# A change to a kernel

A Trainium2 kernel in raw Bass. Each change is traced through the code before it is run; then its result is given, and at the end why.

## The inputs

From the reference program:

~~~python
D_MODEL = 1024
BATCH = 1
SEQ = 256
DEPTH = 1
CHUNK = 64
D_MIX = D_MODEL
GM_GROUPS = 8
GM_GROUP_DIM = 64
GM_WIDTH = GM_GROUPS * GM_GROUP_DIM
GM_BLOCK = 128
DN_HEADS = 4
DN_HEAD_DIM = 128
DN_WIDTH = DN_HEADS * DN_HEAD_DIM
DN_CONV = 4
D_IN = 2 * GM_WIDTH + 4 * DN_WIDTH + 2 * DN_HEADS
D_FF = 2816
EPS = 1e-6
DEPTH_2 = 2
HEAD_DIM = 64
FOX_HEADS = 8
FOX_WIDTH = FOX_HEADS * HEAD_DIM
POOL_GROUPS = 4
POOL_WINDOWS = (2, 4, 8, 16)
POOL_WIDTH = D_MODEL - FOX_WIDTH
POOL_GROUP_DIM = POOL_WIDTH // POOL_GROUPS
Q_BLOCK = 128
IN_COLS = 4 * FOX_WIDTH + FOX_HEADS + POOL_WIDTH
SPLITS = (FOX_WIDTH, 2 * FOX_WIDTH, 3 * FOX_WIDTH, 4 * FOX_WIDTH, 4 * FOX_WIDTH + FOX_HEADS)
RWKV_HEADS = D_MODEL // HEAD_DIM
DECAY_LORA = 64
AAA_LORA = 64
MV_LORA = 32
GATE_LORA = 160
D_FF_2 = -(-(8 * D_MODEL) // (3 * 256)) * 256
RMS_EPS = 1e-6
GN_EPS = 64e-5
N_EVEN = (DEPTH_2 + 1) // 2
N_ODD = DEPTH_2 // 2
_drawn_inputs = setup_inputs
def setup_inputs(seed=0):
    out = dict(first_inputs(seed))
    for name, value in second_inputs(seed + 1).items():
        if name != "x":
            out[name + "_2"] = value
    return out
def setup_inputs(seed=0):
    import zlib
    import numpy as np
    out = dict(_drawn_inputs(seed))
    spreads = {}
    factors = {'gm_ln_b': 6.432,
     'hy_q_gain_2': 4.054,
     'hy_k_gain_2': 4.273,
     'rw_k_k_2': 6.054,
     'rw_ln_b_2': 6.831}
    for name, (base, spread) in spreads.items():
        noise = np.random.default_rng([zlib.crc32(name.encode()), seed]).standard_normal(out[name].shape)
        drawn = base * np.exp(spread * noise) if base else spread * noise
        out[name] = __import__('jax').numpy.asarray(drawn.astype(out[name].dtype))
    for name, factor in factors.items():
        out[name] = (out[name] * factor).astype(out[name].dtype)
    return out
~~~

## The kernel

This version passes the check below. Parts that the changes do not touch are left out, as marked.

~~~python
import itertools
from contextlib import ExitStack
import numpy as np
import concourse.bass as bass
from concourse import mybir
P = 128
TOK = 256
TT = TOK // P
D = 1024
KT = D // P
FF = 2816
GROUPS = FF // 256
# ... lines 13 to 77 left out
def shape_constants():
# ... lines 79 to 100 left out
    cols, at = [], {}
    n = 0
    for name, m in parts.items():
        at[name] = n
        cols.append(np.asarray(m).astype(np.float32))
# ... lines 106 to 109 left out
    cols.append(np.zeros((P, P), np.float32))
    cols.append(np.where(i > j, np.float32(-1e30), np.float32(0)).astype(np.float32))
# ... lines 112 to 115 left out
    cols.append(np.broadcast_to(pool, (P, 64)))
    n += 64
    at["restart"] = n
    cols.append(np.broadcast_to((np.arange(TOK) % 64 != 0).astype(np.float32), (P, TOK)))
    n += TOK
    return np.ascontiguousarray(np.concatenate(cols, 1)), at
# ... lines 122 to 143 left out
def build(nc, stream, consts, vectors, x_in, rows, kept_x, out):
# ... lines 145 to 159 left out
    with ctx:
# ... lines 161 to 174 left out
        MORE_AT = H_AT + 2 * KT * TOK
# ... lines 176 to 183 left out
        psum = ctx.enter_context(nc.psum_tensor("psum", [P, 8, 512], F32))
# ... lines 185 to 204 left out
        S = {}
        def s(name):
            if name not in S:
                S[name] = sem(name)
            return S[name]
# ... lines 210 to 228 left out
        def high(eng, c, i=None):
# ... lines 230 to 261 left out
        def ffn_tile(slot, bank, k, j):
            w = (slice(None), slot, slice(k * 256 + j * P, k * 256 + j * P + P))
            nc.tensor.matmul(psum[:, bank, :].rearrange("p (a n) -> p a n", a=2), whi[w], f_both[:, :, k, :], start=k == 0, stop=False,
                             skip_group_check=True)
            return nc.tensor.matmul(psum[:, bank, 0:TOK], wlo[w], f_hi[:, k, :], start=False, stop=k == KT - 1, skip_group_check=True)
        def idle_products(count):
            for _ in range(count):
                nc.tensor.matmul(psum[:, 7, 0:256], idle[:, 0:P], idle, start=True, stop=True)
        def ffn_columns(slot, banks, wait=None):
# ... lines 271 to 276 left out
        def columns_out(slot, bank, hi=hhi, lo=hlo, halves=(0, 1), wait=None):
            for j in halves:
                for k in range(KT):
# ... lines 280 to 282 left out
                    mm = three_passes(psum[:, bank, j * 256:(j + 1) * 256], whi[w], wlo[w], hi[:, k, :], lo[:, k, :],
                                      True, k == 0, k == KT - 1)
            return mm
        def idle_constants(count, bank):
            for _ in range(count):
                nc.tensor.matmul(psum[:, bank, 0:256], const("ident"), con[:, 0:256], start=True, stop=True)
        def tokens_out(slot, bank, hi=hhi, lo=hlo, n=256, halves=(0, 1), order=range(KT), wait=None, between=None):
            for m in halves:
                for k in order:
# ... lines 292 to 297 left out
                    mm = three_passes(psum[:, bank, m * 256:m * 256 + n], whi[w], wlo[w], hi[t], lo[t],
                                      False, k == order[0], k == order[-1])
            return mm
        def quarter_out(slot, bank, part, tokens):
            j = part // 2
            out = psum[:, bank, j * 256:(j + 1) * 256]
# ... lines 304 to 330 left out
        def mean_squares(eng, n, stage):
# ... lines 332 to 334 left out
            for i, part in enumerate(pieces(stage)):
                eng.wait_ge(x_ready, 4 * (stage - 1) + i + 1)
                for m, cols in part:
                    nc.scalar.activation(junk[:, m, cols], x[:, m, cols], ACT.Square, scale=1.0 / 32,
# ... lines 339 to 344 left out
        def scaled_rows(eng, n):
# ... lines 346 to 349 left out
            nc.vector.reciprocal(stat[:, 4:6], stat[:, 2:4]).then_inc(S["rms_scale"], 1)
            eng.wait_ge(S["rms_scale"], scale_at[n] + 2)
            nc.vector.tensor_scalar(xn[:, 0, :], x[:, 0, :], stat[:, 4:5], None, ALU.mult).then_inc(S["rows_scaled"], 1)
        def halves_scalar(eng, n, stage, gain, h=hhi, amid=None):
            base = 4 * (stage - 1)
            def square(i, ready, to):
                m, half = HALVES[i]
                cols = slice(half * 512, half * 512 + 512)
                eng.wait_ge(x_ready, ready + i + 1)
                nc.scalar.activation(junk[:, m, cols], x[:, m, cols], ACT.Square, scale=1.0 / 32,
# ... lines 360 to 365 left out
            def root(count):
                eng.wait_ge(S["rms_scale"], scale_at[n] + count)
                nc.scalar.activation(stat[:, 2:4], stat[:, 0:2], ACT.Sqrt, bias=stat[:, 63:64]).then_inc(S["rms_root"], 1)
            rms = STAGES[stage - 1][0] == "rms"
            first = base - 4 if rms else base
            nc.scalar.activation(stat[:, 40 + n:41 + n], stat[:, 63:64], ACT.Sqrt)
            eng.wait_ge(S["rms_scale"], scale_at[n])
            square(0, first, 16)
            square(1, first, 16)
# ... lines 375 to 377 left out
            square(2, first, 16)
            square(3, first, 16)
# ... lines 380 to 400 left out
        def halves_vector(eng, n, stage, gain, R):
# ... lines 402 to 407 left out
            def inverse_root(step, squares, at, to):
# ... lines 409 to 412 left out
                nc.vector.reciprocal(stat[:, to:to + 2], stat[:, 2:4]).then_inc(S["rms_scale"], 1)
# ... lines 414 to 439 left out
        def scale_row(eng, n, R, bank):
            eng.wait_ge(s("r_spread"), spread_at[n])
            nc.vector.tensor_copy(R, psum[:, bank, 0:TOK]).then_inc(S["rms_scale"], 1)
            eng.wait_ge(S["rms_scale"], scale_at[n + 1])
        spread_at = {n_: n_ + 1 if n_ < 5 else n_ for n_ in norm_of.values()}
        def over_tokens(R):
            return R.rearrange("p (a n) -> p a n", a=1).broadcast_to((P, 2, TOK))
# ... lines 447 to 453 left out
        def first_plain_tiles(eng, name, n, h, tiles, spread=None):
            c, b = CH[name], proj_bank(name)
# ... lines 456 to 475 left out
        def right_half(eng, c, g, which, i=None, f=0):
# ... lines 477 to 481 left out
        def pieces_scalar(eng, n, stage, highs):
# ... lines 483 to 510 left out
            else:
                eng.wait_ge(S["x_loaded"], 16)
                for c in range(2):
                    for j in range(4):
# ... lines 515 to 520 left out
                        cols = slice(j * 512, j * 512 + 512)
                        nc.scalar.activation(whi[:, c, cols], raw[:, c, cols], ACT.Copy).then_inc(s("first_high"), 1)
# ... lines 523 to 533 left out
        def pieces_vector(eng, n, stage, factor):
# ... lines 535 to 541 left out
            def first_low(c, j):
                cols = slice(j * 512, j * 512 + 512)
                eng.wait_ge(s("first_high"), 4 * c + j + 1)
                nc.vector.tensor_tensor(wlo[:, c, cols], raw[:, c, cols], whi[:, c, cols].bitcast(F32), ALU.subtract)\
# ... lines 546 to 570 left out
            nc.vector.reciprocal(stat[:, 4:6], stat[:, 2:4]).then_inc(S["rms_scale"], 1)
# ... lines 572 to 594 left out
        def spread_scale(eng, n, bank):
            eng.wait_ge(s("masks_loaded"), 16)
            eng.wait_ge(S["rms_scale"], scale_at[n + 1] - 1)
            nc.tensor.matmul(psum[:, bank, 0:TOK], const("ones"), diagonal.rearrange("p m t -> p (m t)"), start=True, stop=True)\
# ... lines 599 to 719 left out
        def ffn_vector(eng, f, n, next_lows=None):
# ... lines 721 to 765 left out
        def four(m):
            return m.rearrange("p (a n) -> p a n", a=1).broadcast_to((P, 4, m.shape[1]))
# ... lines 768 to 773 left out
        bank_read = {6: s("bank_read6"), 7: s("bank_read7")}
        PROJ = {}
        for name_ in names:
            if name_[0] in ("w_in", "hy_w_in", "rw") and name_ != FOX_NARROW:
                PROJ[name_] = len(PROJ)
        def proj_bank(name):
            return 6 + PROJ[name] % 2
        def plain_loaded(eng, c):
            eng.wait_ge(raw_loaded[c % RAW], 16 * (c // RAW + 1))
        def plain_columns(slot, bank, h, wait=None, parts=range(4)):
            for part in parts:
                j = part // 2
                for k in range(4 * (part % 2), 4 * (part % 2) + 4):
                    if wait and j == 0:
                        wait(k)
                    mm = nc.tensor.matmul(psum[:, bank, j * 256:(j + 1) * 256], raw[:, slot, k * 256 + j * P:k * 256 + j * P + P],
                                          h[:, k, :], start=k == 0, stop=k == KT - 1)
            return mm
        def plain_tokens(slot, bank, h, wait=None, n=256, parts=range(4), between=None):
            for part in parts:
                m = part // 2
                for k in range(4 * (part % 2), 4 * (part % 2) + 4):
# ... lines 796 to 799 left out
                    mm = nc.tensor.matmul(psum[:, bank, m * 256:m * 256 + n], h[:, k, m * P:m * P + P],
                                          raw[:, slot, k * 256:k * 256 + n], start=k == 0, stop=k == KT - 1)
            return mm
        def project(eng, name, form, **kw):
            c, q = CH[name], PROJ[name]
# ... lines 805 to 808 left out
            if q >= 2:
                eng.wait_ge(bank_read[6 + q % 2], q // 2)
            form(c % RAW if c in PLAIN else c % SPLIT, 6 + q % 2, **kw).then_inc(chunk_used, 1)
        def quarter(eng, name, form, part, h):
            c, q = CH[name], PROJ[name]
            if part == 0:
                plain_loaded(eng, c)
                if q >= 2:
                    eng.wait_ge(bank_read[6 + q % 2], q // 2)
# ... lines 818 to 822 left out
        def read(ins, name):
            return ins.then_inc(bank_read[proj_bank(name)], 1)
# ... lines 825 to 828 left out
        def tokens_out_late(slot, bank, order, late, wait):
            for tiles in ([k for k in order if k not in late], late):
                for m in range(TT):
                    for k in tiles:
# ... lines 833 to 835 left out
                        mm = three_passes(psum[:, bank, m * 256:m * 256 + 256], whi[w], wlo[w], hhi[t], hlo[t],
                                          False, (k, m) == (order[0], 0), k == order[-1], skip=True)
            return mm
        def out_tensor(eng, kind, ready, order, n, stage, late=()):
            for j in range(4):
                c = CH[(kind, 0, j)]
                eng.wait_ge(low_made, LOWS[c])
                if j < 2:
                    eng.wait_ge(bank_read[6 + j], sum(1 for n_, q_ in PROJ.items() if USE[CH[n_]] < USE[c] and q_ % 2 == j))
# ... lines 845 to 854 left out
        hs = area(MORE_AT, KT, TOK)
# ... lines 856 to 895 left out
        W_IN = lambda j: ("w_in", 0, j)
# ... lines 897 to 902 left out
        GATE_ROWS = proj_bank(W_IN(12))
        gates = psum[:, GATE_ROWS, 256:272].rearrange("p (m k) -> p m k", m=2)
        gate_y = Rm[0:8, 0:2, :].rearrange("p a n -> p (a n)")
        def mix1_scalar(eng, highs, st):
# ... lines 907 to 923 left out
            def silu(order, j):
# ... lines 925 to 927 left out
                else:
                    eng.wait_ge(bank_read[proj_bank(W_IN(j))], PROJ[W_IN(j)] // 2 + 1)
# ... lines 930 to 949 left out
            nc.scalar.activation(hhi[:, :, :], hs, ACT.Copy).then_inc(s("m1_sp_high"), 1)
# ... lines 951 to 961 left out
            def gelu(j, to):
                projected(eng, W_IN(j))
                read(nc.scalar.activation(to, bank2(proj_bank(W_IN(j))), ACT.Gelu_apprx_tanh), W_IN(j))
# ... lines 965 to 972 left out
            def gate(j):
                projected(eng, W_IN(j))
                at, made = (j - 10) * 256, bank2(proj_bank(W_IN(j)))
                nc.scalar.activation(zg[:, :, at:at + P], made[:, :, 0:P], ACT.Silu)
                for c in range(2):
                    ins = nc.scalar.activation(zg[rows_of(c, 1), :, at + P:at + 2 * P], made[half_rows(c), :, P:2 * P], ACT.Silu)
# ... lines 979 to 1008 left out
        def mix1_vector(eng, st):
# ... lines 1010 to 1012 left out
            steps = Steps(eng, "dve_step")
            nc.vector.memset(cin[:, :, 0:3], 0.0).then_inc(s("m1_pads_low"), 1)
            scale_row(eng, n, R_mix, 4)
            for k in range(KT):
                nc.vector.scalar_tensor_tensor(out=hs[:, k, :], in0=bank2(k // 2)[:, k % 2, :], scalar=vec[:, gain + k:gain + k + 1],
# ... lines 1018 to 1022 left out
            read(nc.vector.tensor_tensor(cin[:, :, 3:259], bank2(proj_bank(W_IN(6))), over_tokens(R_mix), ALU.mult), W_IN(6))
# ... lines 1024 to 1029 left out
            steps(nc.vector.tensor_tensor(mh(ba_y), gates[:, :, 4:8],
                                          alog[:, 4:8].rearrange("p (a h) -> p a h", a=1).broadcast_to((P, 2, 4)), ALU.add))
            nc.vector.tensor_scalar(spl, ba_y, 0.0, None, ALU.max).then_inc(s("m1_y"), 1)
            tap = lambda k, t: vec[:, VEC_AT["conv"] + 12 * k + t:VEC_AT["conv"] + 12 * k + t + 1]
            def first_conv():
                eng.wait_ge(bank_read[6], 1)
# ... lines 1036 to 1045 left out
            def conv(j):
                projected(eng, W_IN(j))
                src = bank2(proj_bank(W_IN(j)))
# ... lines 1049 to 1064 left out
            nc.vector.scalar_tensor_tensor(out=mh(ba_g), in0=mh(spl), scalar=-1.0,
                                           in1=ealog.rearrange("p (a h) -> p a h", a=1).broadcast_to((P, 2, 4)),
                                           op0=ALU.mult, op1=ALU.mult).then_inc(s("m1_g"), 1)
            eng.wait_ge(s("m1_g"), 1)
            over = lambda v, w: v.rearrange("p (h a) -> p h a", a=1).broadcast_to((P, v.shape[1], w))
            nc.vector.tensor_scalar(ngB, over(ba_g, 64), -1.0, None, ALU.mult).then_inc(s("m1_ngB"), 1)
            conv(7)
            over8 = lambda name: const(name, 64).rearrange("p (a n) -> p a n", a=1).broadcast_to((P, 8, 64))
# ... lines 1073 to 1076 left out
            eng.wait_ge(bank_read[proj_bank(W_IN(12))], 1)
            steps(nc.vector.reciprocal(k_inv, k_sq))
# ... lines 1079 to 1115 left out
            nc.vector.tensor_tensor(hlo[:, :, :], hs, hhi[:, :, :].bitcast(F32), ALU.subtract).then_inc(s("m1_pads_low"), 1)
# ... lines 1117 to 1129 left out
            def chunk(c, after_r=None, after_w=None):
# ... lines 1131 to 1163 left out
                for p in range(2):
                    r = rows_of(c, p)
                    made, to = of_parity(psum[r, 3, :], p), of_parity(Om[r, m, :], p)
                    if c:
                        nc.vector.tensor_tensor(to, made, of_parity(OQ[r, :, :].rearrange("p h d -> p (h d)"), p), ALU.add)\
                            .then_inc(s("m1_o"), 1)
                    else:
                        nc.vector.tensor_copy(to, made).then_inc(s("m1_o"), 1)
# ... lines 1172 to 1174 left out
            for j in (2, 3):
                eng.wait_ge(bank_read[proj_bank(W_IN(j))], PROJ[W_IN(j)] // 2 + 1)
# ... lines 1177 to 1180 left out
            def layer_normed():
                eng.wait_ge(s("m1_lnroot"), 1)
                steps(nc.vector.reciprocal(lnr[:, 2:4], lnr[:, 0:2]))
# ... lines 1184 to 1187 left out
                for k, op in enumerate((ALU.mult, ALU.add)):
                    ins = nc.vector.tensor_tensor(va, va, lnp[:, k:k + 1, :].broadcast_to((P, 2, 512)), op)
# ... lines 1190 to 1193 left out
            def gate_gains():
                for j in (10, 11):
                    eng.wait_ge(bank_read[proj_bank(W_IN(j))], PROJ[W_IN(j)] // 2 + 1)
                nc.vector.tensor_tensor(all_heads(zg), all_heads(zg), dnn.rearrange("p (a d) -> p a d", a=1).broadcast_to((P, 8, P)),
# ... lines 1198 to 1207 left out
            steps(nc.vector.reciprocal(orr, ort))
# ... lines 1209 to 1214 left out
            def gated(j):
                name = W_IN(j)
                eng.wait_ge(bank_read[proj_bank(name)], PROJ[name] // 2 + 1)
# ... lines 1218 to 1232 left out
        def mix1_tensor(eng, st):
# ... lines 1234 to 1254 left out
            first_scaled = lambda slot, bank, h, parts: plain_columns(slot, bank, h, lambda k: eng.wait_ge(S["h_low"], 8 * n + k + 1), parts)
            quarter(eng, W_IN(7), first_scaled, 0, hs)
# ... lines 1257 to 1262 left out
            for part in (1, 2, 3):
                quarter(eng, W_IN(7), first_scaled, part, hs)
            def split_quarter(j, part, of_tokens):
                name = W_IN(j)
                c, q = CH[name], PROJ[name]
                if part == 0:
                    eng.wait_ge(s("m1_pads_low"), 2)
                    eng.wait_ge(low_made, LOWS[c])
                    eng.wait_ge(bank_read[6 + q % 2], q // 2)
# ... lines 1272 to 1274 left out
            def columns(j, part):
                if W_IN(j) in MIX1_SPLIT:
                    split_quarter(j, part, False)
                else:
                    quarter(eng, W_IN(j), plain_columns, part, hs)
            def tokens(j, part):
                if W_IN(j) in MIX1_SPLIT:
                    split_quarter(j, part, True)
                else:
                    quarter(eng, W_IN(j), plain_tokens, part, hs)
            columns(4, 0)
            columns(4, 1)
# ... lines 1287 to 1301 left out
            def square_sums(t0, bank):
                for m in range(2):
                    for h in range(4):
                        for c in (2 * m, 2 * m + 1):
                            at = 8 * m + 2 * h
                            mm = nc.tensor.matmul(psum[rows_of(c, h), bank, at:at + 2], sq[:, t0 + h, c * 64:c * 64 + 64],
# ... lines 1308 to 1331 left out
            columns(4, 2)
            columns(4, 3)
# ... lines 1334 to 1359 left out
            for n_ in range(len(LEVELS)):
                j, part = (5, 8, 9)[n_ // 2], 2 * (n_ % 2)
                level_x(n_)
                columns(j, part)
                level_t(n_)
                columns(j, part + 1)
            columns(9, 2)
            columns(9, 3)
# ... lines 1368 to 1400 left out
                mm.then_inc(s("m1_w"), 1)
            def state_and_out(c):
                m = c // 2
                eng.wait_ge(s("m1_wb"), 2 * c + 2)
                if c < 3:
                    for h in range(4):
                        r = rows_of(c, h)
                        mm = nc.tensor.matmul(state_sum(h), ktok[r, m, h * P:(h + 1) * P], Wb[r, h * P:(h + 1) * P],
                                              start=True, stop=True)
                    mm.then_inc(s("m1_spsum"), 1)
                if c:
                    eng.wait_ge(s("m1_o"), 2 * c)
                for h in range(4):
                    r = rows_of(c, h)
                    mm = nc.tensor.matmul(psum[r, 3, h * P:(h + 1) * P], ATm[r, 4 * m + h, :], Wb[r, h * P:(h + 1) * P],
                                          start=True, stop=True)
                mm.then_inc(s("m1_opsum"), 1)
            def mixed(m):
                eng.wait_ge(s("m1_ln"), 1)
                for g in range(8):
                    p0 = (g % 2) * 64
                    mm = nc.tensor.matmul(psum[p0:p0 + 64, MIXED_BANK[m], (g // 2) * P:(g // 2) * P + P],
                                          va[:, m, g * 64:g * 64 + 64], wsT[:, g, :], start=True, stop=True)
                mm.then_inc(s("m1_mixed"), 1)
            solved(0)
            tokens(2, 3)
            state_and_out(0)
            tokens(3, 0)
            tokens(3, 1)
            from_state(1)
            tokens(3, 2)
            tokens(3, 3)
            solved(1)
            tokens(10, 0)
            state_and_out(1)
            tokens(10, 1)
            tokens(10, 2)
            from_state(2)
            tokens(10, 3)
            tokens(11, 0)
            solved(2)
            tokens(11, 1)
            state_and_out(2)
            tokens(11, 2)
            tokens(11, 3)
            from_state(3)
            columns(0, 0)
            columns(0, 1)
            solved(3)
            columns(0, 2)
            state_and_out(3)
            columns(0, 3)
            mixed(0)
# ... lines 1454 to 1460 stand in the diff
                    for m in range(2):
                        order = const("ident", 192)[:, 64:192] if k else const("ident")
# ... lines 1463 to 1468 stand in the diff
        def mix1_pool(eng, levels):
            eng.wait_ge(s("m1_lt"), 1)
            for n_ in levels:
                for g in range(2):
                    eng.wait_ge(s("m1_xsum"), 2 * n_ + g - 1)
                    nc.gpsimd.tensor_tensor(LT_now[:, 4 * g:4 * g + 4, :], LTm[:, 4 * g:4 * g + 4, :],
                                            four(const(f"half{LEVELS[n_]}", 64)), ALU.mult).then_inc(s("m1_level_masked"), 1)
        fqk = area(0, 8, 256)
        fsq = area(2048, 4, 512)
        qn = area(4096, 4, 512)
        lfB = area(6144, 2, 8 * P)
        fv = area(8192, 2, 512)
        fog = area(9216, 2, 512)
        U = area(10240, 4, 272)
        WA = area(11328, 4, 272)
        WB = area(12416, 4, 272)
        pooled = area(13504, 4, 256)
        pw = area(14528, 4, P)
        FL = area(15040, 2, 512)
        FP = area(16064, 2, 512)
        FT = area(17088, 2, 512)
        yo = area(18112, 2, 512)
        sf = area(19136, 256)
        f_bias, f_neg_bias = sf[0:8, 0:1], sf[0:8, 1:2]
        f_y, f_abs, f_l, f_n = (area(9216 + 256 * k, TOK)[0:8, :] for k in range(4))
        fneg = sf[:, 104:128]
        fsum, frec = sf[:, 128:144], sf[:, 144:160]
        qk_sq, qk_root, qk_scale = sf[:, 160:192], sf[:, 192:224], sf[:, 224:256]
        eps_k, eps_q = 52, 54
        R_fox = area(19456, TOK)
        UNITS = [(0, [p, p + 2, p + 1, p + 3]) for p in (0, 4)] + [(1, [p, p + 1]) for p in (0, 2, 4, 6)]
        def fox_scalar(eng, highs, st):
            n, stage = norm_of[st], STAGES.index(st)
            eng.dma_start(fin, rows["final_norm"].partition_broadcast(P)).then_inc(s("rows_loaded"), 16)
            eng.dma_start(pw, rows["pool_w"].rearrange("g c d -> c g d")).then_inc(s("rows_loaded"), 16)
            eng.dma_start(f_bias, rows["f_bias"].rearrange("(h a) -> h a", a=1)).then_inc(s("rows_loaded"), 16)
            N = lambda j: ("hy_w_in", 0, j)
            def square(j):
                projected(eng, N(j))
                nc.scalar.activation(fsq[:, j, :], psum[:, proj_bank(N(j)), :], ACT.Square).then_inc(s("m2_sq"), 1)
            def amid_halves(i):
                if i == 2:
                    square(0)
                else:
                    highs.upto(CH[N(i + 1)])
            halves_scalar(eng, n, stage, VEC_AT["fox_gain"], amid=amid_halves)
            steps = Steps(eng, "act_step")
            eng.wait_ge(s("m2_rms"), 1)
            for at, eps in ((eps_q, 64 * EPS), (eps_k, EPS)):
                ins = nc.scalar.activation(stat[:, at:at + 2], stat[:, 50:52], ACT.Square, scale=float(np.sqrt(eps)))
            steps(ins)
            def root(j):
# ... lines 1521 to 1525 left out
            def values(j):
                projected(eng, N(j))
                for m in range(2):
                    ins = nc.scalar.activation(fv[:, m, (j - 4) * 256:(j - 4) * 256 + 256], bank2(proj_bank(N(j)))[:, m, :],
                                               ACT.Copy, scale=stat[:, 4 + m:5 + m])
                read(ins, N(j))
            def exps(u):
# ... lines 1533 to 1537 left out
                for k, h in enumerate(heads):
                    nc.scalar.activation(FP[:, u % 2, k * keys:(k + 1) * keys], FL[:, u % 2, k * keys:(k + 1) * keys], ACT.Exp,
                                         scale=-1.0, bias=fneg[:, 4 * u + k:4 * u + k + 1], accum_out=fsum[:, 8 * m + h:8 * m + h + 1])\
                        .then_inc(s("m2_p"), 1)
            def copy_turned(u):
                eng.wait_ge(s("m2_pturned"), u + 1)
                if u >= 2:
                    eng.wait_ge(s("m2_pv"), u - 1)
# ... lines 1546 to 1589 left out
            for j in (6, 7):
                projected(eng, N(j))
                for m in range(2):
                    ins = nc.scalar.activation(fog[:, m, (j - 6) * 256:(j - 6) * 256 + 256], bank2(proj_bank(N(j)))[:, m, :],
# ... lines 1594 to 1605 left out
        def fox_vector(eng, st):
            halves_vector(eng, norm_of[st], STAGES.index(st), VEC_AT["fox_gain"], R_fox)
            steps = Steps(eng, "dve_step")
            N = lambda j: ("hy_w_in", 0, j)
            eng.wait_ge(S["rms_scale"], scale_at[norm_of[st]] + 5)
            nc.vector.reciprocal(stat[:, 50:52], stat[:, 4:6]).then_inc(s("m2_rms"), 1)
            def scaled_pool(j):
                projected(eng, N(j))
                read(nc.vector.tensor_tensor(U[:, 2 * (j - 9):2 * (j - 9) + 2, 16:272], bank2(proj_bank(N(j))), over_tokens(R_fox),
# ... lines 1615 to 1620 left out
            def head_scaled(j):
                eng.wait_ge(s("m2_root"), 2 * j + 2)
                steps(nc.vector.reciprocal(eight(qk_scale, j), eight(qk_root, j)))
                read(nc.vector.tensor_tensor(qn[:, j, :].rearrange("p (h d) -> p h d", h=8),
                                             psum[:, proj_bank(N(j)), :].rearrange("p (h d) -> p h d", h=8),
                                             eight(qk_scale, j).rearrange("p (h a) -> p h a", a=1).broadcast_to((P, 8, 64)),
# ... lines 1627 to 1629 left out
            scale_row(eng, norm_of[st], R_fox, 1)
            nc.vector.tensor_tensor(f_y, psum[0:8, 5, 0:TOK], R_fox[0:8, :], ALU.mult).then_inc(s("m2_y"), 1)
            for j in range(1, 4):
                head_lengths(j)
                head_scaled(j)
            eng.wait_ge(s("m2_turned"), 3)
            for m in range(2):
                nc.vector.tensor_scalar(lfB[:, m, :].rearrange("p (h a) -> p h a", h=8),
                                        psum[:, 4, 8 * m:8 * m + 8].rearrange("p (h a) -> p h a", a=1).broadcast_to((P, 8, P)),
                                        -1.0, None, ALU.mult).then_inc(s("m2_keys"), 1)
            scaled_pool(9)
            for b in range(2):
                eng.wait_ge(s("m2_turned"), b + 4)
                nc.vector.tensor_copy(fqk[:, 4 + 2 * b:6 + 2 * b, :], bank2(2 + b)).then_inc(s("m2_keys"), 1)
            for t in (U, WA, WB):
                ins = nc.vector.memset(t[:, :, 0:16], 0.0)
            steps(ins)
            def pool_sums():
                for j in (9, 10):
                    eng.wait_ge(bank_read[proj_bank(N(j))], PROJ[N(j)] // 2 + 1)
                src = U
                for g0, dst in enumerate((WA, WB, WA, WB)):
                    back = 2 ** g0
                    steps(nc.vector.tensor_tensor(dst[:, g0:4, 16:272], src[:, g0:4, 16:272], src[:, g0:4, 16 - back:272 - back],
                                                  ALU.add))
                    src = dst
            def pool_means():
                for g, t in enumerate((WA, WB, WA, WB)):
                    inv = const("pool", 64)[:, 16 * g:16 * g + 16]
                    nc.vector.scalar_tensor_tensor(out=pooled[:, g, 16:256], in0=t[:, g, 32:272], scalar=1.0 / 2 ** (g + 1),
                                                   in1=U[:, g, 32:272], op0=ALU.mult, op1=ALU.subtract).then_inc(s("m2_pool"), 1)
                    steps(nc.vector.tensor_tensor(t[:, g, 16:32], t[:, g, 16:32], inv, ALU.mult))
                    nc.vector.tensor_tensor(pooled[:, g, 0:16], t[:, g, 16:32], U[:, g, 16:32], ALU.subtract)\
                        .then_inc(S["m2_pool"], 1)
            def logits(u):
                m, heads = UNITS[u]
                nh, keys = len(heads), P * (m + 1)
                eng.wait_ge(s("m2_logits"), u + 1)
                if u >= 2:
                    eng.wait_ge(s("m2_p"), sum(len(x_[1]) for x_ in UNITS[:u - 1]))
                L3 = FL[:, u % 2, :].rearrange("p (h k) -> p h k", h=nh)
                mask = const("causal") if m == 0 else const("zero_causal", 256)
                per = nh // 2
                mask = mask.rearrange("p (a b k) -> p a b k", a=1, b=1).broadcast_to((P, 2, per, keys))
                made = psum[:, 0:2, 0:256].rearrange("p r (h k) -> p r h k", h=per)
                nc.vector.tensor_tensor(L3.rearrange("p (r h) k -> p r h k", r=2), made, mask, ALU.subtract)\
                    .then_inc(s("m2_masked"), 1)
                eng.wait_ge(S["m2_masked"], u + 1)
                nc.vector.tensor_reduce(fneg[:, 4 * u:4 * u + nh], L3, AX_X, ALU.min).then_inc(s("m2_neg"), 1)
            for u in range(4):
                logits(u)
            scaled_pool(10)
            logits(4)
# ... lines 1683 to 1699 stand in the diff
                    nc.vector.scalar_tensor_tensor(out=hlo[:, 4 + g, :], in0=bank2(b)[:, g % 2, :],
                                                   scalar=vec[:, VEC_AT["pool_scale"] + g:VEC_AT["pool_scale"] + g + 1],
                                                   in1=hhi[:, 4 + g, :].bitcast(F32), op0=ALU.mult, op1=ALU.subtract)\
                        .then_inc(s("m2_ylo"), 1)
            for b in range(2):
                eng.wait_ge(s("m2_yhi"), 5 + b)
                nc.vector.tensor_tensor(hlo[:, 2 * b:2 * b + 2, :], bank2(2 + b), hhi[:, 2 * b:2 * b + 2, :].bitcast(F32),
                                        ALU.subtract).then_inc(s("m2_ylo"), 1)
        def fox_tensor(eng, st):
            N = lambda j: ("hy_w_in", 0, j)
            n = norm_of[st]
            def forget(tiles):
                for k in tiles:
                    w = (slice(None), CH[N(8)] % SPLIT, slice(k * 256, k * 256 + 8))
                    mm = three_passes(psum[0:8, 5, 0:TOK], whi[w], wlo[w], hhi[:, k, :], hlo[:, k, :], True, k == 0, k == KT - 1)
                return mm
            c, b = CH[N(0)], proj_bank(N(0))
            eng.wait_ge(low_made, LOWS[c])
            for k in range(KT):
                if k == 4:
                    turn_half(eng, n, 4 * (STAGES.index(st) - 2), 3)
                    eng.wait_ge(low_made, LOWS[CH[N(8)]])
                    forget(range(4))
                eng.wait_ge(S["h_low"], 8 * n + k + 1)
                for m in range(TT):
                    w, t = (slice(None), c % SPLIT, slice(k * 256, k * 256 + 256)), (slice(None), k, slice(m * P, m * P + P))
                    mm = three_passes(bank2(b)[:, m, :], whi[w], wlo[w], hhi[t], hlo[t], False, (k, m) == (0, 0), k == KT - 1, skip=True)
            mm.then_inc(chunk_used, 1)
            forget(range(4, KT)).then_inc(chunk_used, 1)
            def turn(j, banks):
                for b in range(2):
                    for k in range(2):
                        for m in range(2):
                            at = m * 256 + k * P
                            mm = nc.tensor.transpose(psum[:, banks[b], k * 256 + m * P:k * 256 + m * P + P],
                                                     qn[:, j + b, at:at + P], const("ident"))
                    mm.then_inc(s("m2_turned"), 1)
            def quarter_of(j, part):
                name = N(j)
                c, q = CH[name], PROJ[name]
                if part == 0:
                    eng.wait_ge(low_made, LOWS[c])
                    eng.wait_ge(bank_read[proj_bank(name)], q // 2)
                mm = quarter_out(c % SPLIT, proj_bank(name), part, j in (5, 6, 7))
                if part == 3:
                    mm.then_inc(chunk_used, 1)
            project(eng, N(1), tokens_out)
            spread_scale(eng, n, 1)
            project(eng, N(2), tokens_out)
            project(eng, N(3), tokens_out)
            eng.wait_ge(bank_read[proj_bank(N(0))], PROJ[N(0)] // 2 + 1)
            eng.wait_ge(bank_read[proj_bank(N(1))], PROJ[N(1)] // 2 + 1)
            turn(0, (0, 1))
            eng.wait_ge(s("m2_l"), 2)
            for m in range(2):
                nc.tensor.matmul(psum[:, 4, 8 * m:8 * m + 8], f_n[:, m * P:m * P + P], const("ident", 8)[0:8, :], start=True, stop=False)
                mm = nc.tensor.matmul(psum[:, 4, 8 * m:8 * m + 8], f_l[:, m * P:m * P + P], const("ident", 8)[0:8, :],
                                      start=False, stop=True)
            mm.then_inc(s("m2_turned"), 1)
            project(eng, N(9), columns_out)
            eng.wait_ge(bank_read[proj_bank(N(2))], PROJ[N(2)] // 2 + 1)
            eng.wait_ge(bank_read[proj_bank(N(3))], PROJ[N(3)] // 2 + 1)
            turn(2, (2, 3))
            project(eng, N(4), tokens_out)
            def logits(u):
                m, heads = UNITS[u]
                keys = P * (m + 1)
                if u:
                    eng.wait_ge(s("m2_masked"), u)
                def place(h):
                    at = heads.index(h) * keys % 256
                    return psum[:, h % 2, at:at + keys]
                for h in sorted(heads):
                    r, t = slice((h % 2) * 64, (h % 2) * 64 + 64), h // 2
                    nc.tensor.matmul(place(h), fqk[r, t, m * P:(m + 1) * P], fqk[r, 4 + t, 0:keys], start=h < heads[0] + 2,
                                     stop=False, skip_group_check=True)
                for h in sorted(heads):
                    mm = nc.tensor.matmul(place(h), lfB[:, 0, h * P:(h + 1) * P], const("upto_all", keys), start=False, stop=m == 0,
                                          skip_group_check=True)
                    if m == 1:
                        mm = nc.tensor.matmul(place(h)[:, P:2 * P], lfB[:, 1, h * P:(h + 1) * P], const("upto_all"), start=False,
                                              stop=True, skip_group_check=True)
                mm.then_inc(s("m2_logits"), 1)
            def values(u):
                m, heads = UNITS[u]
                eng.wait_ge(s("m2_pt"), u + 1)
                for k, h in enumerate(heads):
                    for t in range(m + 1):
                        mm = nc.tensor.matmul(psum[:, 4 + m, h * 64:h * 64 + 64],
                                              FT[:, u % 2, (k * (m + 1) + t) * P:(k * (m + 1) + t + 1) * P],
                                              fv[:, t, h * 64:h * 64 + 64], start=t == 0, stop=t == m)
                mm.then_inc(s("m2_pv"), 1)
            def turn_p(u):
                eng.wait_ge(s("m2_p"), sum(len(x_[1]) for x_ in UNITS[:u + 1]))
                if u >= 2:
                    eng.wait_ge(s("m2_pt"), u - 1)
                for k in range(4):
                    mm = nc.tensor.transpose(bank4(2 + u % 2)[:, k, :], FP[:, u % 2, k * P:(k + 1) * P], const("ident"))
                mm.then_inc(s("m2_pturned"), 1)
            quarter_of(5, 0)
            eng.wait_ge(s("m2_unit"), 2)
            eng.wait_ge(s("m2_keys"), 4)
            logits(0)
            quarter_of(5, 1)
            quarter_of(5, 2)
            logits(1)
            quarter_of(5, 3)
            turn_p(0)
            quarter_of(10, 0)
            logits(2)
            values(0)
            quarter_of(10, 1)
            turn_p(1)
            quarter_of(10, 2)
            logits(3)
            values(1)
            quarter_of(10, 3)
            turn_p(2)
            quarter_of(6, 0)
            logits(4)
            values(2)
            quarter_of(6, 1)
            turn_p(3)
            quarter_of(6, 2)
            logits(5)
            values(3)
            quarter_of(6, 3)
            turn_p(4)
            quarter_of(7, 0)
            quarter_of(7, 1)
            values(4)
            turn_p(5)
            quarter_of(7, 2)
            quarter_of(7, 3)
            values(5)
            eng.wait_ge(s("m2_pool"), 8)
            eng.wait_ge(s("m2_masked"), 6)
            eng.wait_ge(s("rows_loaded"), 144)
            for b in range(2):
# ... lines 1839 to 1847 stand in the diff
                                                 yo[:, m, (2 * b + k) * P:(2 * b + k) * P + P], const("ident"))
                mm.then_inc(s("m2_oturned"), 1)
            out_tensor(eng, "hy_w_out", s("m2_ylo"), {4: 1, 5: 2, 6: 3, 7: 4, 0: 5, 1: 5, 2: 6, 3: 6},
                       norm_of[st] + 1, STAGES.index(st) + 1)
        DECAY = float(np.exp(-0.5))
        ar = area(0, 2, 8 * 256).rearrange("p s (k t) -> p s k t", k=8)
        kk = ar[:, 0, :, :]
        rr = ar[:, 1, :, :]
        kx = area(4096, 8, 256)
        sw = area(6144, 8, 256)
        aa = area(8192, 8, 256)
        vt = area(10240, 2, D)
        roots = area(10240, 8, 256)
        shifted = area(12288, 8, 256)
        variant_x = [area(H_AT + KT * TOK * i, KT, TOK) for i in range(2)]
        ht = area(16384, 8, 257)
        sums = area(18440, 8, 256)
        rk = shifted
        bk = [area(at, 2, D) for at in (6144, 14336)]
        bkT = [[bk[1][:, 0, :], bk[1][:, 1, :]], [area(MORE_AT, 1024), area(21504, 1024)]]
        T_half = [area(12288 + 512 * q, 8, 64) for q in range(2)]
        TTr_half = [[area(13312 + 512 * q, 8, 64) for q in range(2)],
                    [area(MORE_AT + 2048 + 512 * q, 8, 64) for q in range(2)]]
        X_half = [area(MORE_AT + 1024 + 512 * q, 8, 64) for q in range(2)]
        LR = [[area(16384 + 2048 * m + 1024 * q, 8, P) for q in range(2)] for m in range(2)]
        AK = [[area(H_AT + 2048 * m + 1024 * q, 8, P) for q in range(2)] for m in range(2)]
        LT_level = [area(20480 + 512 * q, 8, 64) for q in range(2)]
        R_all, U_all = (area(at, 2, 8, 64) for at in (4096, 5120))
        Z, Z_decayed = area(21504, 8, 64), area(22016, 8, 64)
        s3m = area(22528, 512)
        pc = s3m[:, 0:32].rearrange("p (k c) -> p k c", k=8)
        bonus = s3m[:, 32:64]
        vsum, vbonus, gvar, groot, gscale = (s3m[:, 64 + 32 * k:96 + 32 * k] for k in range(5))
        Y = x
        yt = area(0, 8, 256)
        gate_copy = area(6144, 8, 256)
        bv = area(8192, 2, D)
        bv_gated = area(16384, 8, 256)
        ysq = area(12288, 2, D)
        gm_hi, gm_lo = ahi[:, 1, 0, :], alo[:, 1, 0, :]
        gt_hi, gt_lo = ahi[:, 1, 1, :], alo[:, 1, 1, :]
        lw = area(20488, 3, 256)
        V_AT = lambda name, k: vec[:, VEC_AT[name] + k:VEC_AT[name] + k + 1]
        VARIANTS = (2, 1, 4, 5, 0, 3)
        FIRST_OF = {0: 4, 4: 0, 5: 8}
        RW = lambda j: ("rw", 0, j)
        L0, L1, L2 = (CH.get(("lora", 0, j)) for j in range(3))
        GATE_BANK, BONUS_BANK, TURNED = (0, 1, 2, 1), (3, 0, 3, 0), (4, 5, 2, 3)
        LATE_SUMS = {at_: i_ + 1 for i_, at_ in enumerate((("y", 0), ("y", 1), ("g", 0), ("y", 2), ("g", 1), ("y", 3), ("g", 2)))}
        PASSES = [(m, q) for m in range(2) for q in range(2)]
        values_summed = {1: 3, 2: 6, 3: 10}
        state_summed = {0: (1, 2), 1: (4, 5), 2: (8, 9), 3: (12, 13)}
# ... lines 1900 to 1915 left out
        def rwkv_scalar(eng, highs, st):
# ... lines 1917 to 1928 left out
            for j in range(4):
                name = RW(4 + j)
                projected(eng, name)
                read(nc.scalar.activation(kx[:, 2 * j:2 * j + 2, :], bank2(proj_bank(name)), ACT.Copy), name)
# ... lines 1933 to 1953 left out
            for j in range(4):
# ... lines 1955 to 1958 left out
                read(nc.scalar.activation(rr[:, 2 * j:2 * j + 2, :], bank2(proj_bank(name)), ACT.Copy), name)
# ... lines 1960 to 1967 left out
            def copy_values(j):
# ... lines 1969 to 1971 left out
                read(nc.scalar.activation(vt[:, :, j * 256:(j + 1) * 256], bank2(proj_bank(name)), ACT.Copy), name)
# ... lines 1973 to 2001 left out
            def squares(w):
                m, q = PASSES[w]
                eng.wait_ge(s("rw_y"), 4 * m + 4)
                cols = slice(q * 512, q * 512 + 512)
                nc.scalar.activation(ysq[:, m, cols], Y[:, m, cols], ACT.Square).then_inc(s("rw_roots"), 1)
# ... lines 2007 to 2013 left out
            def deviation(w):
                eng.wait_ge(s("rw_moments"), w + 1)
                hs = slice(8 * w, 8 * w + 8)
                nc.scalar.activation(groot[:, hs], gvar[:, hs], ACT.Sqrt, scale=1.0 / 64, bias=stat[:, 59:60])\
# ... lines 2018 to 2071 left out
        def rwkv_vector(eng, st):
            n = norm_of[st]
            steps = Steps(eng, "dve_step")
# ... lines 2075 to 2094 left out
            def unit_kk(b):
# ... lines 2096 to 2098 left out
                steps(nc.vector.reciprocal(roots[:, k, :], roots[:, k, :]))
                steps(nc.vector.tensor_tensor(kk[:, k, :], kk[:, k, :], roots[:, k, :], ALU.mult))
            mix_variant(1)
            for j in range(4):
                name = RW(4 + j)
                eng.wait_ge(bank_read[proj_bank(name)], PROJ[name] // 2 + 1)
# ... lines 2105 to 2131 left out
            for j in range(0, 4):
                eng.wait_ge(bank_read[proj_bank(RW(j))], PROJ[RW(j)] // 2 + 1)
# ... lines 2134 to 2147 left out
            def value_sums(j):
                eng.wait_ge(bank_read[proj_bank(RW(8 + j))], PROJ[RW(8 + j)] // 2 + 1)
                steps(nc.vector.tensor_reduce(heads_of(vsum, j), values_of(j), AX_X, ALU.add))
            def centre_values(j):
                for m in range(TT):
                    means = heads_of(vsum, j)[:, m, :].rearrange("p (h a) -> p h a", a=1).broadcast_to((P, 4, 64))
# ... lines 2154 to 2163 left out
            over8 = lambda name: const(name, 64).rearrange("p (a n) -> p a n", a=1).broadcast_to((P, 8, 64))
# ... lines 2165 to 2203 left out
            over64 = lambda v: v.rearrange("p (h a) -> p h a", a=1).broadcast_to((P, 8, 64))
# ... lines 2205 to 2216 left out
            def normed(w):
                eng.wait_ge(s("rw_roots"), (5, 6, 9, 10)[w])
                y3, hs = piece(Y, w), slice(8 * w, 8 * w + 8)
                steps(nc.vector.reciprocal(gscale[:, hs], groot[:, hs]))
                nc.vector.tensor_tensor(y3, y3, over64(gscale[:, hs]), ALU.mult).then_inc(s("rw_yn"), 1)
# ... lines 2222 to 2300 left out
        def rwkv_tensor(eng, st):
# ... lines 2302 to 2305 left out
            def first(v, bank, half, c, at, width, stride):
                plain_loaded(eng, c)
                for k in range(KT):
                    eng.wait_ge(s("rw_mixed"), 8 * v + k + 1)
                    mm = nc.tensor.matmul(psum[0:width, bank, half * 256:half * 256 + 256],
# ... lines 2311 to 2317 left out
            def made(v):
                return lambda k: eng.wait_ge(s("rw_mixed"), 8 * v + k + 1)
            for j in range(4):
                project(eng, RW(4 + j), plain_columns, h=variant_x[0], wait=made(0) if j == 0 else None)
# ... lines 2322 to 2324 left out
            first(1, 0, 0, L0, 0, P, 256).then_inc(s("rw_first"), 1)
            square_sums(3)
            first(2, 0, 1, L0, 0, P, 256).then_inc(s("rw_first"), 1)
            eng.wait_ge(s("rw_root"), 2)
            first(3, 1, 0, L0, P, P, 256).then_inc(chunk_used, 1)
            first(3, 1, 1, L1, D, 32, 32).then_inc(s("rw_first"), 1)
# ... lines 2331 to 2360 left out
            for j in range(3):
                project(eng, RW(8 + j), plain_tokens, h=variant_x[1], wait=made(5) if j == 0 else None,
# ... lines 2363 to 2573 left out
            def turned(src, b, bank):
                for k in range(2):
                    for m in range(2):
                        mm = nc.tensor.transpose(psum[:, bank, k * 256 + m * P:k * 256 + m * P + P],
# ... lines 2578 to 2639 left out
        def rwkv_pool(eng):
            eng.wait_ge(s("rw_scaled"), 1)
            def level_mask(m, n):
                over8 = const(f"half{LEVELS[n]}", 64).rearrange("p (a n) -> p a n", a=1).broadcast_to((P, 8, 64))
# ... lines 2644 to 2648 left out
            def to_tokens(m, i_):
                pcb = pc[:, :, 2 * m:2 * m + 2].rearrange("p k (c a) -> p k c a", a=1).broadcast_to((P, 8, 2, 64))
# ... lines 2651 to 2653 left out
            def decayed(c):
                eng.wait_ge(s("rw_z"), c)
                nc.gpsimd.tensor_tensor(Z_decayed, Z, pc[:, :, c:c + 1].broadcast_to((P, 8, 64)), ALU.mult)\
# ... lines 2657 to 2670 left out
        def _(sp):
# ... lines 2672 to 2703 left out
            for piece, (m, half) in enumerate(HALVES):
                sp.wait_ge(x_ready, 4 * (len(STAGES) - 1) + piece + 1)
                cols = slice(half * 512, half * 512 + 512)
                sp.dma_start(out[m * P:m * P + P, cols], x[:, m, cols]).then_inc(S["stored"], 16)
# ... lines 2708 to 2809 left out
~~~

## The check

Each version is built for the chip and then run in the instruction-level simulator with its race detector on. The run must end, and the outputs must be finite and agree with the reference within bounds. A version can fail by a data race, a semaphore race, a deadlock, NaN or inf, wrong values, a read of memory that it has not written, or a refusal by the build. The simulator fills memory that was never written with NaN and refuses most reads of bytes that still belong to an earlier tile. The race detector takes semaphore waits and drains, with what follows from them, as order. Queue order serves between TensorE's matmuls and transposes, except in the row-tile case below; on another engine it does not order a compute instruction's write after an earlier compute instruction's read, whatever the distance. It also counts as data races, when nothing orders them, two engines on one PSUM bank and 32-partition quadrant, reads included; two matmuls from different row tiles of one tiling mode into one bank and quadrant; and two Pool instructions in which different Q7 cores both read or both write the same 16 partitions, the cores being counted from each operand's start partition. A wait on an engine's compute instruction covers its earlier compute instructions. Most reads of SBUF or PSUM bytes last written under another tensor's name are refused, padding included.

## Change 1, to the kernel above

~~~diff
--- before.py
+++ after.py
@@ -1454,7 +1454,6 @@
             mixed(1)
             columns(1, 0)
             columns(1, 1)
-            columns(1, 2)
             eng.wait_ge(s("m1_on"), 1)
             for b in range(2):
                 for k in range(2):
@@ -1463,6 +1462,7 @@
                         mm = nc.tensor.transpose(psum[:, 1 + b, k * 256 + m * P:k * 256 + m * P + P],
                                                  Om[:, m, (2 * b + k) * P:(2 * b + k) * P + P], order)
                 mm.then_inc(s("m1_oturned"), 1)
+            columns(1, 2)
             columns(1, 3)
             out_tensor(eng, "w_out", s("m1_ylo"), {0: 1, 1: 1, 4: 2, 5: 2, 6: 3, 7: 3, 2: 4, 3: 4}, n + 1, STAGES.index(st) + 1,
                        late=(2, 3))
@@ -1683,17 +1683,24 @@
             pool_sums()
             logits(5)
             pool_means()
-            for m in range(2):
-                eng.wait_ge(s("m2_pv"), 2 if m == 0 else 6)
-                steps(nc.vector.reciprocal(frec[:, 8 * m:8 * m + 8], fsum[:, 8 * m:8 * m + 8]))
-                y3 = yo[:, m, :].rearrange("p (h d) -> p h d", h=8)
-                steps(nc.vector.tensor_tensor(y3, psum[:, 4 + m, :].rearrange("p (h d) -> p h d", h=8),
-                                              frec[:, 8 * m:8 * m + 8].rearrange("p (h a) -> p h a", a=1).broadcast_to((P, 8, 64)),
-                                              ALU.mult))
-            for m in range(2):
-                for j in (6, 7):
-                    eng.wait_ge(bank_read[proj_bank(N(j))], PROJ[N(j)] // 2 + 1)
-                nc.vector.tensor_tensor(yo[:, m, :], yo[:, m, :], fog[:, m, :], ALU.mult).then_inc(s("m2_yo"), 1)
+            def heads_out(m, first, count):
+                hs, made = slice(8 * m + first, 8 * m + first + count), slice(64 * first, 64 * (first + count))
+                steps(nc.vector.reciprocal(frec[:, hs], fsum[:, hs]))
+                steps(nc.vector.tensor_tensor(yo[:, m, made].rearrange("p (h d) -> p h d", h=count),
+                                              psum[:, 4 + m, made].rearrange("p (h d) -> p h d", h=count),
+                                              frec[:, hs].rearrange("p (h a) -> p h a", a=1).broadcast_to((P, count, 64)), ALU.mult))
+            def heads_gated(j):
+                eng.wait_ge(bank_read[proj_bank(N(6 + j))], PROJ[N(6 + j)] // 2 + 1)
+                cols = slice(256 * j, 256 * j + 256)
+                nc.vector.tensor_tensor(yo[:, :, cols], yo[:, :, cols], fog[:, :, cols], ALU.mult).then_inc(s("m2_yo"), 1)
+            eng.wait_ge(s("m2_pv"), 2)
+            heads_out(0, 0, 8)
+            eng.wait_ge(s("m2_pv"), 5)
+            heads_out(1, 0, 6)
+            heads_gated(0)
+            eng.wait_ge(s("m2_pv"), 6)
+            heads_out(1, 6, 2)
+            heads_gated(1)
             for b in range(2):
                 eng.wait_ge(s("m2_yhi"), 2 * b + 2)
                 for g in (2 * b, 2 * b + 1):
@@ -1839,9 +1846,9 @@
                 for g in (2 * b, 2 * b + 1):
                     mm = nc.tensor.matmul(bank2(b)[:, g % 2, :], pw[:, g, :], pooled[:, g, :], start=True, stop=True)
                 mm.then_inc(s("m2_pooled"), 1)
-            eng.wait_ge(s("m2_yo"), 2)
             eng.wait_ge(s("m2_pt"), 6)
             for b in range(2):
+                eng.wait_ge(s("m2_yo"), b + 1)
                 for k in range(2):
                     for m in range(2):
                         mm = nc.tensor.transpose(psum[:, 2 + b, k * 256 + m * P:k * 256 + m * P + P],
~~~

### Trace

1. Hunks in order.
- Hunks 1 and 2, `mix1_tensor`: `columns(1, 2)` moves behind the `m1_on` wait and the `Om` transposes. Touches banks 1, 2, the projection bank of `W_IN(1)`, `chunk_used`, `m1_oturned`.
- Hunk 3, `fox_vector`: the two `m` loops become `heads_out` and `heads_gated`. Touches `frec`, `fsum`, `yo`, `fog`, banks 4 and 5, `m2_pv`, `m2_yo`, `bank_read`.
- Hunk 4, `fox_tensor`: `wait_ge(m2_yo, 2)` becomes `wait_ge(m2_yo, b + 1)` inside the `b` loop. Touches `yo`, banks 2 and 3.

2. Hunks 1 and 2, accumulation. `columns(1, part)` writes bank `6 + PROJ % 2`. In `plain_columns`, part 0 is `j = 0`, k 0..3, part 1 is `j = 0`, k 4..7, part 2 is `j = 1`, k 0..3 with `start=k == 0`, part 3 is `j = 1`, k 4..7. `quarter_out` also takes `j = part // 2`. Before the change the transposes sat between parts 2 and 3; now they sit between parts 1 and 2. Can a transpose clear written bits of an open group? The transposes write `psum[:, 1 + b, ...]`, banks 1 and 2. The Trainium skill, page "PSUM — Partial Sum Buffer", limits the clearing to the bank holding the output, so banks 6 and 7 keep their bits. Parts 2 and 3 stay in order.

3. Hunks 1 and 2, waits. The printed waits of `quarter` and `split_quarter` stand under `if part == 0`, so part 2 carries none of those. Lines 818 to 822 and 1272 to 1274 are left out. The increment order changes only if part 2 increments; in the printed sibling `quarter_of` the increment is at `part == 3`, and part 3 has not moved. Part 2 now follows `wait_ge(m1_on, 1)`. Could `m1_on` depend on part 2? A reader of this projection needs part 3, which already followed that wait, so no new cycle arises. The transposes keep the `m1_on` wait and lose only a TensorE predecessor on another bank.

4. `m2_pv` counts. `UNITS` by hand:
- u=0: m=0, heads 0, 2, 1, 3
- u=1: m=0, heads 4, 6, 5, 7
- u=2: m=1, heads 0, 1
- u=3: m=1, heads 2, 3
- u=4: m=1, heads 4, 5
- u=5: m=1, heads 6, 7

`values(u)` writes `psum[:, 4 + m, h * 64:h * 64 + 64]` and its last matmul increments `m2_pv`. Only TensorE increments it, so the value is u+1 after `values(u)`. Value 2: bank 4 is complete. Value 5: bank 5 columns 0..383 are complete. Value 6: bank 5 columns 384..511 are complete too.

5. `heads_out(0, 0, 8)`: `hs` = 0:8, `made` = 0:512, bank 4, behind `wait_ge(m2_pv, 2)`. `values(2)` to `values(5)` write bank 5, a different bank. `fsum[:, 0:8]` comes from `exps(0)` and `exps(1)`; `values(1)` waits `m2_pt` 2, from `copy_turned(1)`, which waits `m2_pturned` 2, from `turn_p(1)`, which waits `m2_p` 8. That chain orders the accumulator writes before the reciprocal.

6. `heads_out(1, 0, 6)`, data. `hs` = 8:14, `made` = 0:384, shapes [128, 6, 64] on all three operands, one PSUM input, on VectorE: legal. `fsum[:, 8:14]` is heads 0..5 of m=1, written by `exps(2..4)`. `values(4)` waits `m2_pt` 5, behind `turn_p(4)`, which waits `m2_p` ≥ 4+4+2+2+2 = 14. Those six columns are written. `exps(5)` writes columns 14 and 15 of `fsum`, disjoint SBUF bytes. The PSUM bytes read, columns 0..383, are complete at `m2_pv` 5.

7. `heads_out(1, 0, 6)`, bank. Does anything keep this read of bank 5 apart from `values(5)`? The VectorE read covers `psum[:, 5, 0:384]`, all 128 partitions, so all four quadrants. `values(5)` writes `psum[:, 5, 384:448]` and `psum[:, 5, 448:512]`, also all 128 partitions.
- TensorE sequence after `values(4)`: `turn_p(5)`, `quarter_of(7, 2)`, `quarter_of(7, 3)`, `values(5)`.
- `turn_p(5)` waits `m2_p` ≥ 16 and `m2_pt` ≥ 4, both incremented by ScalarE.
- `quarter_of(7, 2)` and `(7, 3)` skip the `part == 0` waits.
- `values(5)` waits `m2_pt` ≥ 6, from `copy_turned(5)`, which waits `m2_pturned` 6 and `m2_pv` 4.

Following these back to VectorE: `exps(5)` depends on `fneg` from VectorE `logits(5)` through `m2_neg`; its wait lines 1533 to 1537 are left out. `logits(5)` stands before `pool_means()` and before the changed block. The instructions of `heads_out` increment only `dve_step` through `steps`; the body of `Steps` is left out, and no printed TensorE or ScalarE line waits on `dve_step`. The first cross-engine increment after the read is `m2_yo` in `heads_gated(0)`, and TensorE waits for it only after `values(5)`. So the read is not ordered before the write.

8. The other direction. Is `values(5)` ordered before the read by an earlier VectorE wait? The waits in front of it include `projected` for N(10) in `scaled_pool(10)`, `m2_logits` 6 and `m2_p` ≥ 12 in `logits(5)`, the `bank_read` waits for N(9) and N(10) in `pool_sums`, `m2_pv` 2 and `m2_pv` 5. On TensorE, `logits(5)` and `quarter_of(10, 3)` precede `values(4)`. The `bank_read` wait for N(6) comes in `heads_gated(0)`, after the read. The removed `wait_ge(m2_pv, 6)` was the line that put the whole bank-5 read behind `values(5)`; it now stands only before `heads_out(1, 6, 2)`. The Trainium skill, page "PSUM — Partial Sum Buffer", states that two engines collide on one bank and quadrant even at different columns, and the check counts such a pair as a data race. The VectorE read and the matmuls of `values(5)` are unordered on bank 5.

9. `heads_gated`. j=0: columns 0:256 of `yo` and `fog`, both m. `values`-side data: heads 0..3, written by the two earlier `heads_out` calls and held by `steps`. `fog[:, m, 0:256]` is written for N(6) and covered by the `bank_read` wait with the same formula as the removed loop. j=1: columns 256:512, behind `heads_out(1, 6, 2)` (`hs` 14:16, `made` 384:512, `m2_pv` 6) and the wait for N(7). Both SBUF inputs start at partition 0. `heads_out(1, 6, 2)` writes `yo[:, 1, 384:512]`, disjoint from what `heads_gated(0)` touches.

10. Hunk 4. b=0 reads `yo[:, m, 0:128]` and `128:256` and waits `m2_yo` 1, which `heads_gated(0)` gives for columns 0:256. b=1 reads 256:512 and waits 2. VectorE alone increments `m2_yo`, total 2 as before. Banks 2 and 3 were last read by `copy_turned(4)` and `(5)`, covered by the kept `wait_ge(m2_pt, 6)`. For a cycle: `heads_gated(1)` needs `m2_pv` 6 and the N(7) read, both produced ahead of TensorE's `m2_yo` waits. The ScalarE order in lines 1546 to 1605 is partly left out; `fog` had to precede `m2_yo` already.

11. Weighing. Steps 2, 3, 5, 6, 9 and 10 close; values and counts agree. Steps 7 and 8 leave a pair that no printed wait orders: `heads_out(1, 0, 6)` reading bank 5 against `values(5)` writing bank 5 on the same quadrants. The missing order holds on every schedule, so the run is expected to fail with a data race, a PSUM bank conflict.

Verdict before the run: it fails with a data race (chance of passing: 4 in 100).

### Result

The version failed with a data race.

~~~text
PsumBankConflict: PSUM bank conflict (core 0): PE WRITE(psum) and the earlier DVE READ(psum) both use PSUM bank 5, partitions 0-31, and nothing orders them: the earlier instruction is DVE instruction #410 and engine PE is only synchronized with DVE instructions through #394.
Prior Instruction I-2804 : DVE TensorTensor wait:S[dve_step]>=51 out=[dt.float32@arena_set+18624:[[30208, 128], [1, 384]]] in=[dt.float32@psum_set+2560:[[4096, 128], [1, 384]], dt.float32@arena_set+19288:[[30208, 128], [1, 6], [0, 64]]] op=AluOpType.mult  update:S[dve_step]++1
Current Instruction I-6369 :  PE Matmult wait:S[m2_pt]>=6 out=[dt.float32@psum_set+2944:[[4096, 128], [1, 64]]] in=[dt.float32@arena_set+8576:[[30208, 128], [1, 64]], dt.float32@arena_set+17600:[[30208, 128], [1, 128]]] start_tensor_calc=True stop_tensor_calc=False tile_size=(128, 128) tile_position=(0, 0) 
~~~

## Trying a fix

Steps 7 and 8 found this: DVE #410, reading 384 columns of bank 5, is `heads_out(1, 0, 6)`; the PE write at `m2_pt` 6 is in `values(5)`. PE knows DVE only through #394. The `m2_pv` 5 wait is the fault; 6 supplies order without stalling TensorE.

~~~diff
--- before.py
+++ after.py
@@ -1696,8 +1696,7 @@
             eng.wait_ge(s("m2_pv"), 2)
             heads_out(0, 0, 8)
-            eng.wait_ge(s("m2_pv"), 5)
+            eng.wait_ge(s("m2_pv"), 6)
             heads_out(1, 0, 6)
             heads_gated(0)
-            eng.wait_ge(s("m2_pv"), 6)
             heads_out(1, 6, 2)
             heads_gated(1)
~~~

`m2_pv` reaches 6 only with the last matmul of `values(5)`, so both VectorE reads of bank 5 follow every write there. The read of bank 4 behind count 2 stays safe, since later units write bank 5. `values(5)` needs nothing from the changed block, so no cycle appears. The column-half gating and both `m2_yo` counts stay. The remaining risk is a hidden fault around the moved `columns(1, 2)` or the earlier transposes; it looks small. Chance of passing: 94 in 100.

The patched version passed the check.

The pass confirms that both VectorE reads of bank 5 may stand behind `values(5)` (not run on a chip). The patch cures the fault, but gives up the early six-head read: `heads_gated(0)` also waits for `values(5)`, and the 6 and 2 split now only lets `heads_gated(0)` and its `m2_yo` increment stand before `heads_out(1, 6, 2)`. As long as `values(5)` writes bank 5, keeping it would need TensorE to wait for that read before `values(5)`, for example on `m2_yo` 1; that was not run, and whether it makes a cycle rests on left-out ScalarE lines, since `heads_gated(0)` waits for the N(6) read. The `columns(1, 2)` move was not tested alone.

## Why change 1 failed

The rule, from the check and the Trainium skill page "PSUM — Partial Sum Buffer": two engines need an order per bank and quadrant, even on disjoint columns. In the passing kernel, `wait_ge(s("m2_pv"), 2 if m == 0 else 6)` held the bank-5 read behind `values(5)`.

A chip would be harmed whenever the two accesses overlap in time: that page reports `PSUM_COLLISION`, status 1004, and mostly wrong data for colliding readers.

The trace in hindsight. Steps 7 and 8 decided it: they named the pair in the message and the lost `m2_pv` 6 wait.

The message settles step 7's doubt about `Steps` and the left-out ScalarE waits: the read updates only `dve_step`, and TensorE's knowledge of VectorE ends before it.

Steps resting on left-out lines: 2 and 3 (body of `quarter_out`, tails of `quarter` and `split_quarter`); 5 to 7 (the `m2_pt` increment in `copy_turned`, waits of `exps`); 9 (start partition from `area`, the `bank_read` increment behind the `fog` writes); 10 (what `copy_turned` reads). The patched version leaves the `columns(1, 2)` move and the `b + 1` waits of hunk 4 as they were. The trace named no second fault, and the run of the patched version showed none.

To carry over. When a PSUM read is split so that part of it starts before the last matmul group of that bank, check every remaining TensorE write to the same bank and quadrant for an order with the early read, in either direction; disjoint columns do not separate them. The same holds for any other two engines on one bank and quadrant.
